# A change to a kernel

A Trainium2 kernel in Tile. Each change is traced through the code before it is run; then its result is given, and at the end why.

## The inputs

From the reference program:

~~~python
D_MODEL = 1024
BATCH = 1
SEQ = 256
DEPTH = 2
N_MIXERS = 2
N_POOL_LAYERS = (DEPTH + 1) // 2
N_GDN_LAYERS = DEPTH // 2
PLE_DIM = 256
D_FF = 4 * D_MODEL
POOL_WINDOWS = (2, 4, 8, 16)
N_POOL_GROUPS = len(POOL_WINDOWS)
POOL_GROUP = D_MODEL // N_POOL_GROUPS
GDN_HEADS = 8
GDN_HEAD_DIM = 128
GDN_KEY_DIM = GDN_HEADS * GDN_HEAD_DIM
GDN_VAL_DIM = GDN_HEADS * GDN_HEAD_DIM
GDN_CONV_DIM = 2 * GDN_KEY_DIM + GDN_VAL_DIM
GDN_IN_DIM = GDN_CONV_DIM + GDN_VAL_DIM + 2 * GDN_HEADS
CONV_WIDTH = 4
CHUNK = 64
DEEPNORM_ALPHA = (2.0 * DEPTH) ** 0.25
DEEPNORM_BETA = (8.0 * DEPTH) ** -0.25
LN_EPS = 1e-5
RMS_EPS = 1e-6
L2_EPS = 1e-6
DEPTH_2 = 1
HEAD_DIM = 64
N_NSA_HEADS = 8
N_NSA_KV = 2
NSA_GROUP = N_NSA_HEADS // N_NSA_KV
N_FOX_HEADS = 8
D_NSA = N_NSA_HEADS * HEAD_DIM
D_FOX = N_FOX_HEADS * HEAD_DIM
D_MIX = D_NSA + D_FOX
D_KV = N_NSA_KV * HEAD_DIM
D_PROJ = D_NSA + 6 * D_KV + 3 * N_NSA_HEADS + 3 * D_FOX + N_FOX_HEADS
CMP_BLOCK = 32
CMP_STRIDE = 16
TOP_K = 4
def setup_inputs(seed=0):
    out = dict(first_inputs(seed))
    for name, value in second_inputs(seed + 1).items():
        if name != "x":
            out[name + "_2"] = value
    return out
def setup_inputs(seed=0):
    import zlib
    import numpy as np
    out = dict(_drawn_inputs(seed))
    spreads = {}
    factors = {'gdn_norm_w': 4.139,
     'ple_gate_b': 6.258,
     'pe_cmp_k_2': 5.227,
     'b_router_2': 2.832,
     'b_up_2': 8.0,
     'b_down_2': 8.0,
     'ln_ple_2': 139.926,
     'ln_f_2': 22.457}
    for name, (base, spread) in spreads.items():
        noise = np.random.default_rng([zlib.crc32(name.encode()), seed]).standard_normal(out[name].shape)
        drawn = base * np.exp(spread * noise) if base else spread * noise
        out[name] = __import__('jax').numpy.asarray(drawn.astype(out[name].dtype))
    for name, factor in factors.items():
        out[name] = (out[name] * factor).astype(out[name].dtype)
    return out
~~~

## The kernel

This version passes the check below. Parts that the changes do not touch are left out, as marked.

~~~python
import ml_dtypes
import numpy as np
from contextlib import ExitStack
import concourse.bass as bass
import concourse.tile as tile
from concourse import mybir
from concourse.bass import ds
F32 = mybir.dt.float32
F32R = mybir.dt.float32r
BF16 = mybir.dt.bfloat16
I32 = mybir.dt.int32
AF = mybir.ActivationFunctionType
OP = mybir.AluOpType
AX = mybir.AxisListType
PSUM = bass.MemoryType.PSUM
P = 128
T = 256
D = 1024
FF = 4096
NK = D // P
# ... lines 21 to 25 left out
NE = 32
# ... lines 27 to 35 stand in the diff
    s = np.arange(T)
    band = np.zeros((4, T, T), np.float32)
    for g, w in enumerate(WINDOWS):
# ... lines 39 to 50 left out
        same = i[:, None] // (2 * b) == i[None, :] // (2 * b)
# ... lines 52 to 58 left out
    alibi = np.where(dist >= 0, -dist, -1e30)
# ... lines 60 to 77 left out
    rows = np.zeros((NE, 4 * NE), np.float32)
# ... lines 79 to 102 left out
    qn, kc, vc, ks, vs, kw, vw, gn, qf, kf, vf, ff = np.split(w, np.cumsum([512] + [128] * 6 + [24] + [512] * 3), 1)
    qn = qn.reshape(D, 2, 4, 64).transpose(0, 2, 1, 3).reshape(D, 512)
# ... lines 105 to 121 left out
def run_all(gen):
    for _ in gen:
        pass
# ... lines 125 to 135 left out
    live, more, filling = [], True, True
# ... lines 137 to 147 left out
        with tc.high_priority(offset=AHEAD):
            live = [c for c in live if next(c, c) is not c]
        yield
class Kernel:
    def __init__(self, ctx, tc, A, out, dbg=None):
        self.ctx, self.tc, self.nc, self.A, self.out = ctx, tc, tc.nc, A, out
        self.dbg = dbg or {}
    def pool(self, name, bufs=1, ctx=None, **kw):
        return (ctx or self.ctx).enter_context(self.tc.tile_pool(name=name, bufs=bufs, **kw))
    def dump(self, name, ap, view=None):
# ... lines 158 to 162 left out
    def bank(self):
        return self.ps.tile([P, 512], F32, tag="ps", name="ps")
    def acc(self):
        return self.pacc.tile([P, 512], F32, tag="acc", name="acc")
    def row(self, ap, eng=None):
        t = self.rows.tile([P, D], F32, tag="row", name="row")
        n = ap.shape[0]
        (eng or self.nc.gpsimd).dma_start(t[:, :n], ap.partition_broadcast(P))
        return t[:, :n]
    def plan(self):
        A, out = self.A, []
# ... lines 174 to 181 stand in the diff
                out += self.pieces(A["ple_gate_w"][i], n * 512)
            w2 = A["mlp_w2"][i].rearrange("(c p) d -> p c d", p=P)
            for c in range(FF // 512 + 1):
                if c < FF // 512:
                    out += self.pieces(A["mlp_w1"][i], c * 512)
# ... lines 187 to 192 left out
    def stream(self):
# ... lines 194 to 196 left out
        for i, ap in enumerate(plan):
            turn = i if i < 4 else (i - len(plan)) % 4
            a, b = ap.shape[1], ap.shape[2]
            raw = self.wraw.tile([P, 2048], F32, tag="wraw", name="wraw")
            r3 = raw[:, : a * b].rearrange("p (a b) -> p a b", b=b)
            nc.sync.dma_start(r3, ap)
            hi = self.wsp.tile([P, 2048], F32R, tag=f"whi{turn}", name="whi")
# ... lines 204 to 210 stand in the diff
            ready.append((h3, l3))
            del raw, r3, hi, lo, h3, l3
            if len(ready) == 3:
                yield ready.pop(0)
        while ready:
# ... lines 216 to 222 left out
        mm = self.nc.tensor.matmul
        mm(ps, lh, rh, start=start, stop=False)
        mm(ps, lh, rl, start=False, stop=False)
        mm(ps, ll, rh, start=False, stop=stop)
    def transpose_split(self, x_tok, tt, nk=NK, hi=None, lo=None):
# ... lines 228 to 234 left out
    def rsqrt(self, v, eps, scale=1.0, eng=None):
# ... lines 236 to 239 left out
        nc.vector.tensor_scalar(a, v, scale, eps, op0=OP.mult, op1=OP.add)
# ... lines 241 to 276 left out
        with self.tc.high_priority(offset=AHEAD):
# ... lines 278 to 290 left out
    def token_major_steps(self, pieces, n, xh, xl, evac, nk=NK, tts=(0, 1)):
        ws = [self.weights() for _ in range(pieces)]
        for tt in tts:
            ps = self.acc()
            k = 0
            for h3, l3 in ws:
                for j in range(h3.shape[1]):
                    t = slice(tt * P, (tt + 1) * P)
                    self.mm3(ps[:, :n], xh[:, k, t], xl[:, k, t], h3[:, j], l3[:, j], k == 0, k == nk - 1)
                    k += 1
                    if k % 2 == 0:
                        yield
            evac(tt, ps[:, :n])
# ... lines 304 to 306 left out
        ps = self.bank()[:n, :T]
# ... lines 308 to 311 left out
        ps = self.bank()[:, :2 * n]
        for tt in range(2):
            nc.tensor.transpose(ps[:, tt * n:(tt + 1) * n], y[:, tt * P:(tt + 1) * P], self.ident[:n, :n])
        return ps.rearrange("p (t c) -> p t c", t=2)
    def pieces(self, w, c0, n=512):
        k = 2048 // n
        v = w.rearrange("(k p) n -> p k n", p=P)
        return [v[:, i:i + k, c0:c0 + n] for i in range(0, v.shape[1], k)]
    def setup(self):
        nc, A = self.nc, self.A
        self.const = self.pool("const")
        self.small = self.pool("small", bufs=4)
        self.rows = self.pool("rows", bufs=2)
        self.ps = self.pool("ps", bufs=4, space=PSUM)
# ... lines 326 to 330 left out
        self.wsp = self.pool("wsp", ctx=self.dense, reuse_waits="tile")
        self.tp = self.pool("tp", bufs=3, ctx=self.dense, reuse_waits="tile")
        self.ident = self.const.tile([P, P], F32, name="ident")
# ... lines 334 to 338 left out
        nc, A = self.nc, self.A
# ... lines 340 to 344 left out
            brow = pp.tile([1, D], F32, name="brow")
            one = pp.tile([1, P], F32, name="one")
# ... lines 347 to 375 left out
    def tmp(self):
        return self.tp.tile([P, 512], F32, tag="tmp", name="tmp")
    def ple_proj(self, pT, pool):
        nc = self.nc
        raw = self.tmp().rearrange("p (k t) -> p k t", k=2)
# ... lines 381 to 384 left out
        h3, l3 = self.weights()
        out = [[self.acc(), self.acc()] for _ in range(2)]
        for tt in range(2):
# ... lines 388 to 394 left out
        nc, A = self.nc, self.A
# ... lines 396 to 416 left out
        nc, A = self.nc, self.A
# ... lines 418 to 455 left out
        for tt in range(2):
# ... lines 457 to 460 left out
        for tt in range(2):
# ... lines 462 to 465 left out
        nc, A = self.nc, self.A
        r = self.act.tile([P, 2, D], F32, name="r")
        x = self.act.tile([P, 2, D], F32, name="x")
        xh = self.act.tile([P, NK, T], F32R, name="xh")
        xl = self.act.tile([P, NK, T], F32R, name="xl")
        self.r, self.x, self.xh, self.xl = r, x, xh, xl
# ... lines 472 to 489 left out
        for tt in range(2):
# ... lines 491 to 495 left out
    def gdn_body(self, x, xh, xl, r, gp, ctx):
        nc, A = self.nc, self.A
        mm = nc.tensor.matmul
# ... lines 499 to 501 left out
        gmask = gp.tile([P, 3 * P], BF16, name="gmask")
# ... lines 503 to 529 left out
        for tt in range(2):
# ... lines 531 to 538 left out
        for tt in range(2):
# ... lines 540 to 553 left out
        for tt in range(2):
# ... lines 555 to 611 left out
        def inverse(hs, data, res):
# ... lines 613 to 639 left out
            X, XT = wide("X", 3, 32), wide("XT", 3, 32)
# ... lines 641 to 732 left out
        def zevac(n):
            def evac(tt, ps):
                d = zs[:, tt, n * 512:(n + 1) * 512]
                t = self.tmp()
                nc.scalar.activation(t, ps, AF.Tanh, scale=0.5)
                nc.vector.scalar_tensor_tensor(d, t, 1.0, ps, op0=OP.add, op1=OP.mult)
# ... lines 739 to 747 stand in the diff
            for tt in range(2):
                for i, h in enumerate(hs):
                    j = gp.tile([P, P], F32, tag="cw", name="junk", bufs=6)
                    nc.scalar.activation(j, o[:, tt, h * P:(h + 1) * P], AF.Square, accum_out=ss[:, tt, i:i + 1])
            rs = self.rsqrt(ss.rearrange("p t h -> p (t h)"), EPS, 1.0 / P)
# ... lines 753 to 763 left out
        data, done = {}, set()
        accs = []
        def outproj(ks):
            for tt in range(2):
                t = slice(tt * P, (tt + 1) * P)
                for n in range(2):
                    for k in ks:
                        h3, l3 = self.wo[k // 4 * 2 + n]
                        self.mm3(accs[tt * 2 + n], xh[:, k, t], xl[:, k, t], h3[:, k % 4], l3[:, k % 4], k == 0, k == NK - 1)
                        yield
# ... lines 774 to 779 stand in the diff
                    yield
                post([2 * b, 2 * b + 1])
                yield
                if b == 1:
                    accs.extend(self.acc() for _ in range(4))
# ... lines 785 to 790 left out
        def numbered(b):
            yield from chain([2 * b, 2 * b + 1], data)
            done.add(b)
        def chains():
            for b in range(4):
# ... lines 796 to 802 stand in the diff
                ns = slice(n * 512, (n + 1) * 512)
                self.addend(tt, n, x[:, tt, ns], ALPHA, accs[tt * 2 + n])
    def rms_norm(self, x, gain, y, n=D):
        nc = self.nc
        ss = self.small.tile([P, 1], F32, tag="ss1", name="ss1")
        nc.scalar.activation(y, x, AF.Square, accum_out=ss)
# ... lines 809 to 812 left out
            self.attention_body(h, xh, xl, u, hout, self.pool("at", ctx=ctx, reuse_waits="tile"))
    def attention_body(self, h, xh, xl, u, hout, ap):
        nc, A = self.nc, self.A
        mm = nc.tensor.matmul
        gp = nc.gpsimd
        def const(name, shape, dt=F32, src=None):
# ... lines 819 to 822 left out
        for tt in range(2):
# ... lines 824 to 832 left out
        alibi = const("c_alibi", [P, 3 * P], BF16)
        slope = const("c_slope", [P, 8 * P], BF16)
        gmask = const("c_gmask", [P, 3 * P], BF16)
        fcum = const("c_fcum", [P, T])
        bfg = const("b_fg", [P, 8], src=A["b_fg_2"].partition_broadcast(P))
        vf = ap.tile([P, 2, 512], F32, name="vf")
        vsw = ap.tile([P, 2, 256], F32, name="vsw")
        def keep(dst, eng):
            def evac(tt, ps):
# ... lines 842 to 848 stand in the diff
            self.split(gf, gh, gl)
            pg = self.narrow(gh, gl, xh, xl)
            nc.scalar.activation(gates, pg[:, :, :24], AF.Tanh, scale=0.5)
            nc.vector.tensor_scalar(gates, gates, 0.5, 0.5, op0=OP.mult, op1=OP.add)
# ... lines 853 to 856 left out
            nc.vector.tensor_tensor(e, e, f, op=OP.min)
# ... lines 858 to 868 stand in the diff
                if n % 2 == 0:
                    wf = self.weights()
                h4, l4 = [x[:, n % 2].rearrange("p (k c) -> p k c", c=P) for x in wf]
                ps = self.acc()[:, :T]
                for k in range(NK):
# ... lines 874 to 880 stand in the diff
        def compress(i):
            src = feat[6 + i]
# ... lines 883 to 911 left out
            else:
                xr = ap.tile([P, 8, NC], F32, name="xr")
                nc.vector.tensor_copy(xr.rearrange("p (g r) c -> p g r c", g=2),
                                      x.rearrange("p (g c) -> p g c", g=2).unsqueeze(2).to_broadcast([P, 2, 4, NC]))
                ps = self.bank()[:8 * NC, :64]
                mm(ps, xr.rearrange("p h c -> p (h c)"), w2[1], start=True, stop=True)
                nc.vector.tensor_mul(vcd.rearrange("p (h d) -> p h d", d=64), cdiag.rearrange("p (h d) -> p h d", d=64),
                                     ps.unsqueeze(1).to_broadcast([8 * NC, 8, 64]))
            yield
        sums = ap.tile([P, 4, 2, 8], F32, name="sums")
        on = ap.tile([P, 2, 512], F32, name="on")
        of = ap.tile([P, 2, 512], F32, name="of")
        g4 = gates.rearrange("p t (h i) -> p t h i", i=3)
        def qn(hd, tt):
            g = hd // 4
            return feat[2 + hd % 4][g * 64:g * 64 + 64, tt * P:(tt + 1) * P]
        def finish(b, part, ps):
            tts, hds = part
            nt, nh = tts.stop - tts.start, hds.stop - hds.start
            c = ap.tile([P, 8], F32, tag="coef", name="coef", bufs=4).rearrange("p (t h) -> p t h", t=nt)
            nc.vector.reciprocal(c, sums[:, b, tts, hds])
            dst = (of if b == 3 else on)[:, tts].rearrange("p t (h d) -> p t h d", d=64)[:, :, hds]
            src = ps.rearrange("p (t h d) -> p t h d", t=nt, d=64)
            if b < 3:
                nc.vector.tensor_mul(c, c, g4[:, tts, hds, b])
            c = c.unsqueeze(3).to_broadcast([P, nt, nh, 64])
            if b in (1, 3):
                nc.vector.tensor_mul(dst, src, c)
            else:
                t = self.tmp().rearrange("p (t h d) -> p t h d", t=nt, d=64)
                nc.vector.tensor_mul(t, src, c)
                nc.gpsimd.tensor_add(dst, dst, t)
        def compressed():
            s = ap.tile([P, 16, NC], F32, name="cs")
            s2 = s.rearrange("p h c -> p (h c)")
            for g in range(2):
                ps = self.bank()[:, :8 * NC].rearrange("p (t h c) -> p t h c", t=2, h=4)
                for tt in range(2):
                    for hd in range(4):
# ... lines 951 to 971 left out
            for tt in range(2):
                ps = self.acc()
                mm(ps, cT[:, tt * P:(tt + 1) * P], vcd, start=True, stop=True)
                finish(0, (slice(tt, tt + 1), slice(0, 8)), ps)
# ... lines 976 to 1034 stand in the diff
        gn = self.rows.tile([P, D], F32, tag="row", name="row")
        gp.dma_start(gn[:, :512], A["gn_nsa_2"].partition_broadcast(P))
        gp.dma_start(gn[:, 512:], A["gn_fox_2"].partition_broadcast(P))
        squares = ap.tile([P, 2, 2, 2], F32, name="squares")
        wo = {}
        def mixed(part, src, g):
            cs = slice(g * 256, g * 256 + 256)
            us = slice(part * 512 + g * 256, part * 512 + g * 256 + 256)
            with self.tc.high_priority(offset=AHEAD):
                nc.vector.tensor_mul(u[:, :, us], src[:, :, cs], gn[:, us].unsqueeze(1).to_broadcast([P, 2, 256]))
                for tt in range(2):
                    junk = ap.tile([P, 256], BF16, tag="junk", name="junk", bufs=1)
                    nc.scalar.activation(junk, src[:, tt, cs], AF.Square, accum_out=squares[:, part, tt, g:g + 1])
                ps = self.bank().rearrange("p (k t) -> p k t", k=2)
                for k in range(2):
                    for tt in range(2):
                        c = us.start + k * P
                        nc.tensor.transpose(ps[:, k, tt * P:(tt + 1) * P], u[:, tt, c:c + P], self.ident)
                ks = slice(part * 4 + g * 2, part * 4 + g * 2 + 2)
                self.split(ps, xh[:, ks], xl[:, ks])
        def factor(part):
            with self.tc.high_priority(offset=AHEAD):
                ss = self.small.tile([P, 2], F32, tag="ss2", name="ss2")
# ... lines 1058 to 1070 left out
        def add(part, tt, accs, rs):
            for n in range(2):
                ns = slice(n * 512, (n + 1) * 512)
                nc.vector.scalar_tensor_tensor(hout[:, tt, ns], accs[n], rs[:, tt:tt + 1], (hout if part else h)[:, tt, ns],
                                               op0=OP.mult, op1=OP.add)
# ... lines 1076 to 1112 left out
        self.dump_tok("fox", of)
    def groups(self):
        wide = [(i, P) for i in range(1, NWIDE)]
        half = [(i, 64) for i in range(NWIDE, NWIDE + NHALF)]
# ... lines 1117 to 1127 stand in the diff
            self.ring, self.places = self.pool("ring", ctx=ctx, reuse_waits="tile"), list(range(NRING))
            self.experts_body(h, u, xh, xl, self.pool("mo", ctx=ctx, reuse_waits="tile"))
    def ring_tile(self, src, dt=F32, keep=False):
        i = self.places.pop(0)
        if not keep:
            self.places.append(i)
        t = self.ring.tile([P, 2048], dt, tag=f"ring{i}", name="ring")
        if src is not None:
            self.nc.sync.dma_start(t.rearrange("p (a b) -> p a b", b=src.shape[2]), src)
        return t
    def expert_pieces(self, e):
        A = self.A
# ... lines 1140 to 1148 left out
        nc, A, mo = self.nc, self.A, self.mo
        mm = nc.tensor.matmul
        gp = nc.gpsimd
        def const(name, shape, dt=F32, src=None):
# ... lines 1153 to 1155 left out
        def tile(name, shape, dt=F32):
            return ro.tile(shape, dt, name=name)
# ... lines 1158 to 1160 left out
        rows = const("c_rows", [P, 4 * NE])
# ... lines 1162 to 1166 left out
        zero, one = tile("zero", [P, NE]), tile("one", [P, NE])
        nc.vector.memset(zero, 0.0)
        nc.vector.memset(one, 1.0)
        for tt in range(2):
# ... lines 1171 to 1175 left out
                junk = ro.tile([P, D], BF16, tag="junk", name="junk", bufs=1)
# ... lines 1177 to 1195 left out
        with self.tc.high_priority(offset=AHEAD):
# ... lines 1197 to 1217 left out
        for tt in range(2):
            mm(ps2[:, :NE], ones, Mb[:, tt], start=tt == 0, stop=tt == 1)
        for tt in range(2):
# ... lines 1221 to 1227 left out
        nc.vector.reduce_sum(rk, krow, axis=AX.X)
# ... lines 1229 to 1237 left out
        nc.vector.reduce_max(most, spill, axis=AX.X)
# ... lines 1239 to 1241 left out
        for j, src in enumerate((code, W)):
# ... lines 1243 to 1264 left out
        for tt in range(2):
            self.split(u[:, tt], self.xp[0][:, tt], self.xp[1][:, tt])
        return ids, over, perm, codes, ws, spare, turned[:, 1]
    def gather(self, pt, n, xg):
        nc = self.nc
        for k0 in range(0, NK, 2):
# ... lines 1271 to 1276 left out
            nc.scalar.copy(xg[:, k0:k0 + 2, :n], ps[:, :2 * n].rearrange("p (k s) -> p k s", k=2))
    def mid(self):
        return self.ps.tile([P, 512], F32, tag="ps", name="mid")
# ... lines 1280 to 1286 stand in the diff
        nc.vector.tensor_mul(g, g, s)
        nc.vector.scalar_tensor_tensor(l, l, 1.0, g, op0=OP.add, op1=OP.mult)
# ... lines 1289 to 1295 stand in the diff
        nc = self.nc
        n = Y.shape[1]
        yh = self.mo.tile([P, 512], F32R, tag="yh", name="yh", bufs=2)[:, :n]
        yl = self.mo.tile([P, 512], F32R, tag="yl", name="yl", bufs=2)[:, :n]
        nc.scalar.activation(yh, Y, AF.Copy, scale=w)
        nc.vector.scalar_tensor_tensor(yl, Y, w, yh.bitcast(F32), op0=OP.mult, op1=OP.subtract)
# ... lines 1302 to 1318 left out
        ps = self.mid()
        for tt in range(2):
            nc.tensor.transpose(ps[:, tt * P:(tt + 1) * P], p[:, tt], self.ident)
        for tt in range(2):
            nc.tensor.matmul(ps[:, T:T + 1], p[:, tt], w[:, tt], start=tt == 0, stop=tt == 1)
        turn = self.mo.tile([P, T], F32R, tag="turn", name="turn", bufs=2)
        nc.scalar.copy(turn, ps[:, :T])
        ww = self.mo.tile([P, 1], F32, tag="ww", name="ww", bufs=2)
        nc.vector.tensor_copy(ww, ps[:, T:T + 1])
        return turn, ww
    def wide_expert(self, h, xg, bias, tiles, slots, before=None, between=None):
        nc = self.nc
        mm = nc.tensor.matmul
        up = [self.acc() for _ in range(4)]
        for j in range(4):
            bias(up[j], j, slice(0, P))
        for k in range(NK):
# ... lines 1336 to 1342 stand in the diff
        aT = [self.swiglu(up[i], up[2 + i]) for i in range(2)]
        Y = [self.mid(), self.mid()]
# ... lines 1345 to 1349 left out
        turn, ww = slots()
        for n in range(2):
            self.scatter(h, Y[n], ww, turn, [slice(0, P)], [n])
    def half_expert(self, h, xg, bias, tiles, slots, before=None, between=None):
        nc = self.nc
        mm = nc.tensor.matmul
        half = [slice(0, 64), slice(64, P)]
        G, L = self.acc(), self.acc()
# ... lines 1358 to 1367 left out
        aT = self.swiglu(G, L)
        Y = self.mid()
# ... lines 1370 to 1374 left out
        turn, ww = slots()
        self.scatter(h, Y, ww, turn, half, [0, 1])
    def quarter_expert(self, h, xg, bias, tiles, slots, before=None, between=None, after=None):
        nc = self.nc
        mm = nc.tensor.matmul
        part = [slice(32 * j, 32 * j + 32) for j in range(4)]
        U = self.mid() if after else self.acc()
# ... lines 1382 to 1392 left out
        aT = self.swiglu(U[:, :256], U[:, 256:])
        Y = self.mid()[:, :256]
        for f in range(8):
            if f % 2 == 0:
                if before:
                    before(NK + f // 2)
                t = next(tiles).rearrange("p (a b) -> p a b", a=2)
            for j in range(4):
# ... lines 1401 to 1409 stand in the diff
        self.mo = mo
        tiles = {0: [self.ring_tile(p) for p in self.expert_pieces(0)]}
        gctx = ExitStack()
        gx = self.pool("gx", ctx=gctx, reuse_waits="tile")
# ... lines 1414 to 1421 left out
            nc.gpsimd.dma_start(bup4[qs].rearrange("e (a c) -> e a c", a=2), bu[:, :, q])
# ... lines 1423 to 1429 stand in the diff
                nc.vector.tensor_scalar(p[:, tt, :P], iota, code[:, tt, 0:1], None, op0=OP.is_equal)
# ... lines 1431 to 1448 left out
        def prepare_group(group):
            p, xg = slots()
            out, n = [], 0
            for e, cap in group:
                for tt in range(2):
                    nc.vector.tensor_scalar(p[:, tt, n:n + cap], iota[:, :cap], codes[:, tt, e:e + 1], None, op0=OP.is_equal)
                out.append((e, cap, p[:, :, n:n + cap].bitcast(F32), xg[:, :, n:n + cap]))
                n += cap
            self.gather(p[:, :, :n], n, xg)
# ... lines 1458 to 1464 stand in the diff
                    ps = self.acc()
                    for k in range(2):
                        mm(ps, pT[:, k, tt * P:(tt + 1) * P], w[:, k, n * 512:(n + 1) * 512], start=k == 0, stop=k == 1)
                    nc.scalar.copy(u[:, tt, n * 512:(n + 1) * 512], ps)
# ... lines 1469 to 1475 left out
            bd = self.rows.tile([P, D], F32, tag="row", name="bdown")
# ... lines 1477 to 1483 left out
        done = 0
# ... lines 1485 to 1525 left out
        rows = self.row(A["ln_f_2"])
# ... lines 1527 to 1532 left out
    def overflow(self, h, over, spare, iota, ctx, again):
        nc, tc, A = self.nc, self.tc, self.A
        mm = nc.tensor.matmul
        ov = self.pool("ov", ctx=ctx)
        one = ov.tile([P, P], F32, name="one")
        nc.vector.memset(one, 1.0)
        left = nc.values_load(over[0:1, 0:1], min_val=0, max_val=T)
        with tc.If(left > 0):
            with tc.For_i(0, NE, 1) as e:
                cw = ov.tile([P, 2, 2], F32, name="cw")
# ... lines 1543 to 1549 stand in the diff
                    p = ov.tile([P, 2, P], F32R, name="po")
                    xg = ov.tile([P, NK, P], F32, name="xo")
                    code = ov.tile([P, 2], F32, name="code1")
# ... lines 1553 to 1555 left out
                    self.gather(p, P, xg)
                    turned = self.turned(p.bitcast(F32), cw[:, :, 1:2])
                    def bias(out, q, rows):
                        b = slice(32 * q, 32 * q + 1)
# ... lines 1560 to 1568 stand in the diff
        nc = self.nc
        for tt in range(2):
            ss = self.small.tile([P, 2], F32, tag="ss2", name="ss2")
# ... lines 1572 to 1591 left out
class Gate:
    def __init__(self, kern, h, wg, pool, gx):
        self.kern, self.h, self.wg, self.pool = kern, h, wg, pool
        nc, A = kern.nc, kern.A
# ... lines 1596 to 1599 left out
        self.mask = pool.tile([P, 4], F32, name="lmask")
# ... lines 1601 to 1607 stand in the diff
    def product(self, pool, xT):
        kern, nc = self.kern, self.kern.nc
        for tt in range(2):
            for n in range(2):
                ns = slice(n * 512, (n + 1) * 512)
                v = pool.tile([P, 512], F32, tag="lv", name="lv")
                nc.vector.tensor_mul(v, self.h[:, tt, ns], self.lp[:, ns])
                ps = kern.mid()
                for k in range(4):
                    nc.tensor.transpose(ps[:, k * P:(k + 1) * P], v[:, k * P:(k + 1) * P], kern.ident)
                nc.scalar.copy(xT[:, n * 4:n * 4 + 4, tt * P:(tt + 1) * P], ps.rearrange("p (k t) -> p k t", k=4))
                yield
        for k in range(NK):
            for tt in range(2):
                for n in range(2):
                    nc.tensor.matmul(self.accs[tt * 2 + n], xT[:, k, tt * P:(tt + 1) * P], self.wg[k // 2][:, k % 2, n * 512:(n + 1) * 512],
                                     start=k == 0, stop=self.left == 0 and k == NK - 1)
                if not (k == 0 and tt == 0):
# ... lines 1626 to 1632 stand in the diff
        mm = nc.tensor.matmul
        if self.left == 1:
            run_all(self.steps)
        self.left -= 1
        ts = self.pool.tile([P, 4, T], F32R, tag="lturn", name="lturn")
        nc.vector.tensor_mul(ts, turn.bitcast(F32).unsqueeze(1).to_broadcast([P, 4, T]), self.mask.unsqueeze(2).to_broadcast([P, 4, T]))
        y = self.pool.tile([P, 256], F32, tag="ly", name="ly")
        nc.vector.scalar_tensor_tensor(y, Y, ww, self.quarters, op0=OP.mult, op1=OP.mult)
        pt = kern.mid()[:, :256]
        for c in range(2):
# ... lines 1643 to 1648 stand in the diff
            for q in range(4):
                mm(z[32 * q:32 * q + 32], yt[:, s], self.wg[k // 2][:, k % 2, q * 256:(q + 1) * 256], start=k == 0, stop=k == NK - 1,
                   tile_position=(0, 32 * q))
        zs = [self.pool.tile([P, 256], F32R, tag=f"lz{i}", name=f"lz{i}") for i in range(2)]
        kern.split(z, *zs)
        for q in range(4):
            for tt in range(2):
                o = self.accs[tt * 2 + q // 2][:, q % 2 * 256:q % 2 * 256 + 256]
                for i, x in enumerate(zs):
                    mm(o, ts[:, q, tt * P:(tt + 1) * P], x, start=False, stop=self.left == 0 and q % 2 == 1 and i == 1)
    def finish(self):
        kern, nc = self.kern, self.kern.nc
        self.out = kern.ring_tile(None, keep=True).rearrange("p (t d) -> p t d", t=2)
        self.sigmoid()
    def sigmoid(self):
        kern, nc = self.kern, self.kern.nc
        ss = kern.small.tile([P, 2], F32, tag="ss2", name="ss2")
        for tt in range(2):
            nc.scalar.activation(self.out[:, tt], self.h[:, tt], AF.Square, accum_out=ss[:, tt:tt + 1])
        rs = kern.rsqrt(ss, EPS, 1.0 / D)
        for tt in range(2):
            for n in range(2):
                nc.scalar.activation(self.out[:, tt, n * 512:(n + 1) * 512], self.accs[tt * 2 + n], AF.Sigmoid, scale=rs[:, tt:tt + 1])
# ... lines 1672 to 1678 stand in the diff
    with ExitStack() as ctx:
# ... lines 1680 to 1685 left out
    A = {n: nc.dram_tensor(n, a.shape, mybir.dt.from_np(a.dtype), kind="ExternalInput").ap() for n, a in arrays.items()}
# ... lines 1687 to 1691 left out
~~~

## The check

Each version is built for the chip and then run in the instruction-level simulator with its race detector on. The run must end, and the outputs must be finite and agree with the reference within bounds. A version can fail by a data race, a semaphore race, a deadlock, NaN or inf, wrong values, a read of memory that it has not written, or a refusal by the build. The simulator fills memory that was never written with NaN and refuses most reads of bytes that still belong to an earlier tile. Tile gives a tile its slot at its first write; tiles of one tag take their slots in the order in which the code first writes them, while other ready work may be reordered; a deadlock over slots is found when the kernel is built.

## Change 1, to the kernel above

~~~diff
--- before.py
+++ after.py
@@ -27,9 +27,8 @@
 NWIDE = 7
 NHALF = 9
 NLATE = 4
-PACE = 2
 FE = 1024
-NRING = 12
+NRING = 14
 AHEAD = 2000
 def constants():
     c = {}
@@ -174,8 +173,7 @@
         for i in range(2):
             if i == 1:
                 out += [A["g_wqkv"][n:n + 2].rearrange("n p k c -> p n (k c)") for n in range(0, 24, 2)]
-                z = self.pieces(A["g_wz"], 0) + self.pieces(A["g_wz"], 512)
-                out = out[:-12] + z + out[-12:] + z
+                out = out + self.pieces(A["g_wz"], 0) + self.pieces(A["g_wz"], 512)
                 out += [p for pair in zip(self.pieces(A["g_wout"], 0), self.pieces(A["g_wout"], 512)) for p in pair]
             out.append(A["ple_proj"][i].rearrange("(k p) d -> p k d", p=P))
             for n in range(2):
@@ -204,7 +202,9 @@
             lo = self.wsp.tile([P, 2048], F32R, tag=f"wlo{turn}", name="wlo")
             h3 = hi[:, : a * b].rearrange("p (a b) -> p a b", b=b)
             l3 = lo[:, : a * b].rearrange("p (a b) -> p a b", b=b)
-            nc.scalar.copy(h3, r3)
+            for i in range(2):
+                c = slice(i * 1024, (i + 1) * 1024)
+                nc.scalar.copy(hi[:, c], raw[:, c])
             for i in range(2):
                 c = slice(i * 1024, (i + 1) * 1024)
                 nc.vector.tensor_sub(lo[:, c], raw[:, c], hi[:, c].bitcast(F32))
@@ -739,9 +739,8 @@
                 d3 = d.rearrange("p (h e) -> p h e", e=P)
                 nc.gpsimd.tensor_mul(d3, d3, normw.unsqueeze(1).to_broadcast([P, 4, P]))
             return evac
-        def zproj(tt):
-            for n in range(2):
-                yield from self.token_major_steps(2, 512, xh, xl, zevac(n), tts=(tt,))
+        def zproj(n):
+            yield from self.token_major_steps(2, 512, xh, xl, zevac(n))
         def post(hs):
             nh = len(hs)
             ss = gp.tile([P, 2, nh], F32, tag="ss", name="ss", bufs=2)
@@ -774,6 +773,7 @@
         def fill():
             for b in range(4):
                 yield from project([2 * b, 2 * b + 1], data)
+            yield from zproj(0)
             yield from zproj(1)
             for b in range(4):
                 while b not in done:
@@ -796,7 +796,6 @@
                 while 2 * b + 1 not in data:
                     yield None
                 yield numbered(b)
-        run_all(zproj(0))
         run_all(pipeline(self.tc, fill(), chains(), 3))
         for tt in range(2):
             for n in range(2):
@@ -842,7 +841,16 @@
                 (nc.scalar.copy if eng else nc.vector.tensor_copy)(dst[:, tt], ps)
             return evac
         gates = ap.tile([P, 2, 24], F32, name="gates")
-        crow = ap.tile([8, T], F32, name="crow")
+        crow = ap.tile([64, 2, T], F32R, name="crow")
+        nc.gpsimd.memset(crow.bitcast(F32), 0.0)
+        parity = ap.tile([64, 2], F32, name="parity")
+        which = ap.tile([64, 4], F32R, name="which")
+        rest = ap.tile([64, T], F32R, name="rest")
+        nc.gpsimd.memset(which.bitcast(F32), 0.0)
+        for r in (slice(0, 8), slice(32, 40)):
+            nc.vector.reduce_sum(parity[r], self.ident[r, r].rearrange("p (j i) -> p i j", i=2), axis=AX.X)
+            pair = self.ident[r, r].rearrange("p (j i) -> p i j", i=2)
+            nc.vector.tensor_add(which[r], pair[:, 0], pair[:, 1])
         def gating():
             gh = ap.tile([P, NK, 32], F32R, name="gh")
             gl = ap.tile([P, NK, 32], F32R, name="gl")
@@ -858,11 +866,20 @@
             nc.scalar.activation(e, e, AF.Exp)
             self.log1p(e, v, w)
             nc.vector.scalar_tensor_tensor(f, f, 0.0, e, op0=OP.min, op1=OP.subtract)
-            psc = self.bank()[:8, :T]
-            mm(psc, f[:, 0], fcum, start=True, stop=False)
-            mm(psc[:, P:], f[:, 1], fcum[:, :P], start=False, stop=True)
-            nc.scalar.copy(crow, psc)
-        feat = [ap.tile([P, T], F32, name=f"feat{n}") for n in range(16)]
+            psc = self.bank()[:64, :T]
+            for r in (slice(0, 8), slice(32, 40)):
+                mm(psc[r], f[:, 0], fcum, start=True, stop=False, tile_position=(0, r.start))
+                mm(psc[r, P:], f[:, 1], fcum[:, :P], start=False, stop=True, tile_position=(0, r.start))
+            a, b = slice(0, 8), slice(32, 40)
+            for i in range(2):
+                one = parity[:, i:i + 1]
+                nc.scalar.activation(crow[a, i], psc[a], AF.Copy, scale=one[a])
+                nc.scalar.activation(rest[b], psc[b], AF.Copy, scale=one[b])
+                nc.vector.scalar_tensor_tensor(crow[b, i], psc[b], one[b], rest[b].bitcast(F32), op0=OP.mult, op1=OP.subtract)
+        keys = (0, 1, 8, 9, 10, 11)
+        feat = [ap.tile([P, 2, T] if n in keys else [P, T], F32, name=f"feat{n}") for n in range(16)]
+        for n in keys:
+            nc.gpsimd.memset(feat[n], 0.0)
         made, done = set(), set()
         def features(ns):
             for n in ns:
@@ -874,7 +891,11 @@
                     self.mm3(ps, h4[:, k], l4[:, k], xh[:, k], xl[:, k], k == 0, k == NK - 1)
                     if k % 4 == 3:
                         yield
-                (nc.scalar.copy if n % 2 else nc.vector.tensor_copy)(feat[n], ps)
+                if n in keys:
+                    nc.scalar.copy(feat[n][:64, 0], ps[:64])
+                    nc.vector.tensor_copy(feat[n][64:, 1], ps[64:])
+                else:
+                    (nc.scalar.copy if n % 2 else nc.vector.tensor_copy)(feat[n], ps)
                 made.add(n)
         kcT = ap.tile([P, NC], F32, name="kcT")
         vcd = ap.tile([8 * NC, 512], F32, name="vcd")
@@ -976,59 +997,66 @@
             done.add(0)
         def causal(b):
             acc = {}
-            def scores(hd):
-                ps = self.bank()
+            def heads(j):
+                return (2 * j, 2 * j + 1) if b == 3 else (j, j + 4)
+            def scores(j):
+                q, k = (feat[12 + j], feat[8 + j]) if b == 3 else (feat[2 + j], feat[b - 1])
+                pss = [self.bank()[:, :2 * n].rearrange("p (i t) -> p i t", i=2) for n in (P, T)]
+                for tt, o in enumerate(pss):
+                    n = (tt + 1) * P
+                    mm(o, q[:, tt * P:n], k[:, :, :n], start=True, stop=False)
+                    if b < 3:
+                        for i, hd in enumerate(heads(j)):
+                            mm(o[:, i], slope[:, hd * P:(hd + 1) * P], alibi[:, tt * P:tt * P + n], start=False, stop=i == 1)
+                    else:
+                        mm(o, which[:, j:j + 1].to_broadcast([64, P]), crow[:, :, :n], start=False, stop=False)
+                        mm(o[:, :, n - P:], gmask[:, 2 * P:], fmask.unsqueeze(1).to_broadcast([P, 2, P]), start=False, stop=True)
+                m = ap.tile([P, 2, 2], F32, tag="m", name="m", bufs=4)
                 for tt in range(2):
-                    o, n = (ps[:, :P], P) if tt == 0 else (ps[:, P:3 * P], T)
-                    t = slice(tt * P, (tt + 1) * P)
-                    if b < 3:
-                        g = hd // 4
-                        mm(o, qn(hd, tt), feat[b - 1][g * 64:g * 64 + 64, :n], start=True, stop=False)
-                        mm(o, slope[:, hd * P:(hd + 1) * P], alibi[:, tt * P:tt * P + n], start=False, stop=True)
-                    else:
-                        j, p0 = hd // 2, hd % 2 * 64
-                        mm(o, feat[12 + j][p0:p0 + 64, t], feat[8 + j][p0:p0 + 64, :n], start=True, stop=False)
-                        mm(o, self.ident[:8, hd:hd + 1].to_broadcast([8, P]), crow[:, :n], start=False, stop=False)
-                        mm(o[:, n - P:], gmask[:, 2 * P:], fmask, start=False, stop=True)
-                m = ap.tile([P, 2], F32, tag="m", name="m", bufs=4)
-                nc.vector.reduce_max(m[:, 0:1], ps[:, :P], axis=AX.X)
-                nc.vector.reduce_max(m[:, 1:2], ps[:, P:3 * P], axis=AX.X)
+                    nc.vector.reduce_max(m[:, tt], pss[tt], axis=AX.X)
                 nc.vector.tensor_scalar(m, m, -0.125, None, op0=OP.mult)
-                p = ap.tile([P, 3 * P], F32, tag="p", name="p", bufs=3)
-                nc.scalar.activation(p[:, :P], ps[:, :P], AF.Exp, bias=m[:, 0:1], scale=0.125, accum_out=sums[:, b, 0, hd:hd + 1])
-                nc.scalar.activation(p[:, P:], ps[:, P:3 * P], AF.Exp, bias=m[:, 1:2], scale=0.125, accum_out=sums[:, b, 1, hd:hd + 1])
-                return p
+                out = []
+                for i, hd in enumerate(heads(j)):
+                    p = ap.tile([P, 3 * P], F32, tag="p", name="p", bufs=4)
+                    for tt, o in enumerate((p[:, :P], p[:, P:])):
+                        nc.scalar.activation(o, pss[tt][:, i], AF.Exp, bias=m[:, tt, i:i + 1], scale=0.125, accum_out=sums[:, b, tt, hd:hd + 1])
+                    out.append(p)
+                return out
             def turn(p):
                 pt = self.bank()
                 for i in range(3):
                     nc.tensor.transpose(pt[:, i * P:(i + 1) * P], p[:, i * P:(i + 1) * P], self.ident)
-                pT = ap.tile([P, 3 * P], F32, tag="pT", name="pT", bufs=3)
+                pT = ap.tile([P, 3 * P], F32, tag="pT", name="pT", bufs=4)
                 nc.scalar.copy(pT[:, :P], pt[:, :P])
                 nc.vector.tensor_copy(pT[:, P:], pt[:, P:3 * P])
                 return pT
             def values(hd, pT):
+                g = hd // 4
                 if hd % 4 == 0:
-                    acc[0] = self.acc()
-                vs = vf[:, :, hd * 64:hd * 64 + 64] if b == 3 else vsw[:, :, (b - 1) * P + hd // 4 * 64:(b - 1) * P + hd // 4 * 64 + 64]
-                o = [acc[0][:, tt * 256 + hd % 4 * 64:tt * 256 + hd % 4 * 64 + 64] for tt in range(2)]
+                    acc[g] = self.acc()
+                vs = vf[:, :, hd * 64:hd * 64 + 64] if b == 3 else vsw[:, :, (b - 1) * P + g * 64:(b - 1) * P + g * 64 + 64]
+                o = [acc[g][:, tt * 256 + hd % 4 * 64:tt * 256 + hd % 4 * 64 + 64] for tt in range(2)]
                 mm(o[0], pT[:, :P], vs[:, 0], start=True, stop=True)
                 mm(o[1], pT[:, P:2 * P], vs[:, 0], start=True, stop=False)
                 mm(o[1], pT[:, 2 * P:], vs[:, 1], start=False, stop=True)
                 if hd % 4 == 3:
-                    finish(b, (slice(0, 2), slice(hd - 3, hd + 1)), acc.pop(0))
+                    finish(b, (slice(0, 2), slice(hd - 3, hd + 1)), acc.pop(g))
                     if b == 3:
-                        mixed(1, of, hd // 4)
-                        done.add(8 + hd // 4)
+                        mixed(1, of, g)
+                        done.add(8 + g)
             a = t = None
-            for hd in list(range(8)) + [None, None]:
-                na = (hd, scores(hd)) if hd is not None else None
+            for j in list(range(4)) + [None, None]:
+                na = scores(j) if j is not None else None
                 yield
-                nt = (a[0], turn(a[1])) if a else None
-                yield
-                if t:
-                    values(*t)
+                nt = []
+                for i in range(2):
+                    if a:
+                        nt.append((heads(j - 1 if j is not None else 3)[i], turn(a[i])))
+                    yield
+                    if t:
+                        values(*t[i])
+                    yield
                 a, t = na, nt
-                yield
             done.add(b)
         fmask = ap.tile([P, P], BF16, name="fmask")
         gp.dma_start(fmask, A["c_fmask"])
@@ -1117,11 +1145,10 @@
         quart = [(i, 32) for i in range(NWIDE + NHALF, NE)]
         last, quart = [quart[-NLATE:]], quart[:-NLATE]
         out = [[(0, P)]]
-        while quart or half:
-            g = []
-            for part in (quart, wide or half, quart, half):
-                g += [part.pop(0)] if part else []
-            out.append(g)
+        while quart:
+            out.append([part.pop(0) for part in (quart, half, quart)])
+            out += [[wide.pop(0)]] if wide else []
+        out += [half[i:i + 2] for i in range(0, len(half), 2)]
         return out + last
     def experts(self, h, u, xh, xl):
         with ExitStack() as ctx:
@@ -1280,7 +1307,7 @@
     def swiglu(self, G, L):
         nc = self.nc
         n = G.shape[1]
-        g, s, l = [self.mo.tile([P, 512], F32, tag=t, name=t, bufs=2)[:, :n] for t in ("sg", "ss", "sl")]
+        g, s, l = [self.mo.tile([P, 512], F32, tag="sg", name=t, bufs=4)[:, :n] for t in ("sg", "ss", "sl")]
         nc.vector.tensor_scalar(g, G, 7.0, None, op0=OP.min)
         nc.scalar.activation(s, g, AF.Sigmoid, scale=1.702)
         nc.vector.tensor_scalar(l, L, 7.0, -7.0, op0=OP.min, op1=OP.max)
@@ -1289,7 +1316,7 @@
         pt = self.mid()
         for i in range(n // P):
             nc.tensor.transpose(pt[:, i * P:(i + 1) * P], l[:, i * P:(i + 1) * P], self.ident)
-        aT = self.mo.tile([P, 4, P], F32, tag="aT", name="aT", bufs=3)
+        aT = self.mo.tile([P, 4, P], F32, tag="aT", name="aT", bufs=2)
         nc.scalar.copy(aT.rearrange("p a b -> p (a b)")[:, :n], pt[:, :n])
         return aT
     def scatter(self, h, Y, w, turn, rows, parts):
@@ -1336,7 +1363,7 @@
             if before:
                 before(k)
             w = next(tiles)
-            for j in range(4):
+            for j in (0, 2, 1, 3):
                 mm(up[j], xg[:, k], w[:, j * 512:(j + 1) * 512], start=False, stop=k == NK - 1)
         if between:
             between()
@@ -1401,9 +1428,10 @@
                 mm(Y[part[j]], aT[:, f % 2, part[f // 2]], t[:, f % 2, j * 256:(j + 1) * 256], start=f == 0, stop=f == 7,
                    tile_position=(0, 32 * j))
         turn, ww = slots()
+        more = after(Y, turn, ww) if after else iter(())
+        next(more, None)
         self.scatter(h, Y, ww, turn, part, range(4))
-        if after:
-            after(Y, turn, ww)
+        run_all(more)
     def experts_body(self, h, u, xh, xl, mo):
         nc, A = self.nc, self.A
         mm = nc.tensor.matmul
@@ -1423,7 +1451,7 @@
         groups = self.groups()
         ready, start = [], []
         def slots():
-            return gx.tile([P, 2, 256], F32R, tag="p", name="p", bufs=2), gx.tile([P, NK, 256], F32, tag="xg", name="xg", bufs=2)
+            return gx.tile([P, 2, P], F32R, tag="p", name="p", bufs=2), gx.tile([P, NK, P], F32, tag="xg", name="xg", bufs=2)
         def first(code, W):
             p, xg = slots()
             for tt in range(2):
@@ -1458,7 +1486,7 @@
             return out
         def ple():
             w = self.ring_tile(A["w_ple_2"].rearrange("(k p) d -> p k d", p=P)).rearrange("p (k d) -> p k d", k=2)
-            pT = mo.tile([P, 512], F32, tag="sg", name="p2T", bufs=2).rearrange("p (k t) -> p k t", k=2)
+            pT = mo.tile([P, 512], F32, tag="sg", name="p2T", bufs=4).rearrange("p (k t) -> p k t", k=2)
             nc.gpsimd.dma_start(pT, A["p2T"].rearrange("(k p) t -> p k t", p=P))
             for tt in range(2):
                 for n in range(2):
@@ -1543,7 +1571,7 @@
                 with nc.allow_non_contiguous_dma(reason="one expert's codes and weights"):
                     for tt in range(2):
                         nc.sync.dma_start(cw[:, tt], spare[ds(e, 1), :, tt * P:(tt + 1) * P].rearrange("e a p -> p (e a)"))
-                brow = ov.tile([P, 512], F32, name="brow")
+                brow = ov.tile([P, 512], F32, tag="lv", name="brow")
                 for q in range(4):
                     nc.sync.dma_start(brow[32 * q:32 * q + 1], A["b_up_2"][ds(e, 1), q * 512:(q + 1) * 512])
                 for r in range(2):
@@ -1560,9 +1588,7 @@
                         mm(out[rows], one[b], brow[b], start=True, stop=False, tile_position=(32 * q, 0))
                     def tiles():
                         for src in self.expert_pieces(e):
-                            t = ov.tile([P, 2048], F32, tag="wo", name="wo", bufs=2)
-                            nc.sync.dma_start(t.rearrange("p (a b) -> p a b", b=src.shape[2]), src)
-                            yield t
+                            yield self.ring_tile(src)
                     self.wide_expert(h, xg, bias, tiles(), lambda: turned)
             again(ov)
     def tail(self, h, u, s, lf, o, sq):
@@ -1601,7 +1627,7 @@
         nc.vector.memset(self.mask, 0.0)
         for q in range(4):
             nc.vector.memset(self.mask[32 * q:32 * q + 32, q:q + 1], 1.0)
-        xT = gx.tile([P, NK, 256], F32, tag="xg", name="xT", bufs=2)
+        xT = kern.ring_tile(None, keep=True).rearrange("p (k t) -> p k t", k=NK)
         self.accs = [kern.acc() for _ in range(4)]
         self.left, self.turn = NLATE, 0
         self.steps = self.product(pool, xT)
@@ -1626,7 +1652,7 @@
                     yield
     def step(self, k):
         self.turn += 1
-        if self.turn <= 6 or self.turn % PACE == 0:
+        if self.turn <= 12 or self.turn % 2 == 0:
             next(self.steps, None)
     def add(self, Y, turn, ww):
         kern, nc = self.kern, self.kern.nc
@@ -1643,6 +1669,7 @@
             nc.tensor.transpose(pt[:, c * P:(c + 1) * P], y[:, c * P:(c + 1) * P], kern.ident)
         yt = self.pool.tile([P, 256], F32, tag="lt", name="lt")
         nc.scalar.copy(yt, pt)
+        yield
         z = kern.mid()[:, :256]
         for k in range(NK):
             s = slice(k % 2 * P + k // 2 * 32, k % 2 * P + k // 2 * 32 + 32)
@@ -1672,7 +1699,7 @@
         self.accs = None
     def again(self, pool):
         self.accs = [self.kern.acc() for _ in range(4)]
-        run_all(self.product(pool, pool.tile([P, 2048], F32, tag="wo", name="xT", bufs=2).rearrange("p (k t) -> p k t", k=NK)))
+        run_all(self.product(pool, self.kern.ring_tile(None).rearrange("p (k t) -> p k t", k=NK)))
         self.sigmoid()
         return self.out
 def emit(tc, A, out, dbg=None):
~~~

### Trace

1. Hunks in order.
- Constants: `PACE` goes, `NRING` 12 to 14.
- `plan`: `g_wz` pieces listed once, after `g_wqkv`.
- `stream`: the hi copy is made in two 1024-column halves.
- `zproj(n)`: covers both token tiles; `fill` runs it for n = 0, 1; the early `run_all(zproj(0))` goes.
- Attention setup: `crow` becomes [64,2,T] F32R; `parity`, `which`, `rest` are new.
- `gating`: `psc` on 64 partitions, two column tiles.
- `feat`: six key tiles are [P,2,T], zeroed, half filled.
- `causal`: head pairs, two banks per score, `p` and `pT` at 4 buffers.
- `groups`: groups no wider than 128.
- `swiglu`: one tag `sg` of 4; `aT` 2 buffers.
- `wide_expert`: j order 0,2,1,3.
- `quarter_expert`: `after` becomes a generator around `scatter`.
- `slots` halved; `ple` takes `sg` with 4 buffers.
- `overflow`: `brow` under `lv`, weights from the ring.
- Gate: `xT` from the ring, step pace, a yield in `add`, `again` from the ring.

2. Weight order. `g_wz` gives 2 pieces per n (K=1024, k=4), so 4 in all. Consumption is 12 `g_wqkv` pieces through `project`, then `zproj(0)` takes 2, `zproj(1)` takes 2, then `g_wout`; the list has that order. The plan is 4 shorter, so `(i - len(plan)) % 4` keeps the turn of each common tail piece. Holding 2 pieces across both `tts`: after the second pop two more are ready, which makes four distinct turns. `post` reads `zs` after both projections in `fill`. The order holds.

3. `stream` reads all of `raw[:, c]`. Could a piece be shorter than 2048? The unchanged subtraction reads the same 2048 columns of `raw` and `hi`, and printed pieces have a*b = 2048. Both halves of `hi` are now written before it.

4. `parity` and `which`. For r = 0:8, `ident[r, r]` viewed as "p i j" summed over j gives 1 where p%2 == i. `pair[:,0]+pair[:,1]` gives 1 where p//2 == j. For 32:40 the diagonal block is the same. `parity` is written only on these rows and read only as `one[a]`, `one[b]`. `which` is zero elsewhere by its memset. Both inputs of the add start in one quadrant.

5. `gating`. `psc[r]` lies at partitions 0:8 and 32:40 with `tile_position=(0, r.start)`, which matches the output's start partition. The Trainium skill's PSUM page says `first_mm` clears the bank for the written quadrants only, so the second `start=True` leaves quadrant 0 alone. `psc[r, P:]` then adds onto set bits. Only written rows of `psc` are read.

6. `crow` values. `crow[a, i]` is the rounded masked row; `rest[b]` rounds the copy on 32:40; `crow[b, i]` is the remainder. `which` has 1 for both rows 2j+i and 32+2j+i, so the K=64 product gives hi+lo for head 2j+i. Zero rows 8:32 and 40:64 come from the memset, so no NaN enters. `rest` is overwritten for i=1 after the subtraction of i=0, a WAR that Tile tracks. The subtraction takes a single PSUM tensor.

7. Key tiles. `feat[n][:64, 0]` and `feat[n][64:, 1]` are filled, the other halves remain zero. For b=3, `feat[8+j]` contracted with `feat[12+j]` over 128 partitions gives head 2j in i=0 and 2j+1 in i=1. For b=1,2, `feat[2+j]` against `feat[b-1]` gives j and j+4, matching `heads`. Printed `qn` and `compress` touch feats 2 to 7, which keep their shape.

8. Score banks. tt=0: o is [P,2,128], 256 columns; tt=1: [P,2,256], 512 columns, exactly one bank. The first matmul covers the whole o with start; slope or `crow` and mask add within it. For b<3 only i=1 carries stop. Does the missing stop on i=0 matter? The skill states `last_mm` behaves as 0x0. `reduce_max` gives [P,2] into `m[:, tt]`, and the Exp bias `m[:, tt, i:i+1]` matches.

9. Loop of `causal`. j=0: `a` is None, `nt` empty. j=1: scores(1), turn of pair 0 with heads(0). j=2: scores(2), turn pair 1, values pair 0. First None: turn pair 3 with heads(3), values pair 2. Second None: `a` None, values pair 3. `p`: pairs 0 and 1 fill four slots; pair 2 is written after the transposes of pair 0. `pT`: at most three live of four. Accumulators: two for b<3, each closed at hd 3 and 7.

10. Could slots deadlock across chains? If two `causal` generators interleaved at once, A0 and B0 would fill all four `p` slots, and A1 and B1 would hold all four `ps` banks before turn(A0) obtains one: a cycle. One generator alone does not have this. How many run together is decided in lines left out, so this remains open, a possible fault without a printed line to prove it.

11. `groups`. 6 wide, 9 half, 16 quarter with 4 late. Six trips take 2 quarters and 1 half (128 columns) and one wide each; 3 halves remain as groups of 128 and 64; the last is 4x32 = 128. `slots` with P columns fits every group and `first`.

12. Space in the expert phase, per partition: ring +2x8 KiB = +16; `p` -2, `xg` -8, swiglu 12 to 8 = -4, `aT` -2. Net 0. `ov` loses 16 KiB of `wo`. The attention pool grows by roughly 11 KiB (keys 6, `crow`/`rest` 2, `p`/`pT` 3); its total cannot be formed.

13. `sg` with 4 buffers: g1, s1, l1, g2; s2 needs a slot, and s1 frees one after the `tensor_mul` of the first call, which depends on nothing later. `aT`: wide holds 2 of 2; the next expert writes after the Y matmuls. No cycle.

14. Ring: `keep=True` for `xT` takes one place, with two added, so rotation has one more than before. `xT` is 8x256 = 2048 columns. `again` takes a place that rotates and its product writes all of it. `brow` shares `lv`, but its readers precede the first `v`.

15. `quarter_expert`: `next(more)` runs `add` to the copy of `yt`; `scatter` follows; `run_all` does `z` and the accumulation. Does `scatter` into `h` spoil the product? Its h reads are the first four steps, taken within the first late expert's twelve `before` calls. By turn 12 more steps than earlier have run, so the accs have been started before the first `add`. What is passed as `after` is left out.

16. Weighing: every printed value, shape and order agrees. The riskiest new access is `mm(o, which[:, j:j+1].to_broadcast([64, P]), crow[:, :, :n], ...)`, closed by the two memsets and the hi/lo writes. The open risks are a slot cycle if causal chains overlap, and attention space. The forecast is a pass.

Verdict before the run: it passes the check (chance of passing: 76 in 100).

### Result

The version deadlocked.

~~~text
DeadlockException: Deadlock detected!
Tile bdown_9558 (needed by I-9559, InstDMACopy from kernel.py::1505) is waiting for a slot of tag 'row' of pool 'rows' (bufs=2); all of that tag's slots are held by row_6708, row_8282.
Tile ps_7444 (needed by I-7445, InstMatmult from kernel.py::972) is waiting for a slot of tag 'ps' (without tag= or offset=, a tile's tag is its name) of pool 'ps' (bufs=4); all of that tag's slots are held by ps_7392, ps_7393, ps_7425, ps_7426.
Tile p_7404 (needed by I-7405, InstActivation from kernel.py::1022) is waiting for a slot of tag 'p' (without tag= or offset=, a tile's tag is its name) of pool 'at' (bufs=4); all of that tag's slots are held by p_7207, p_7210, p_7237, p_7240.
Tile whi_7903 (needed by I-7905, InstTensorCopy from kernel.py::207) is waiting for a slot of tag 'whi3' of pool 'wsp' (bufs=1); all of that tag's slots are held by whi_7322.
If the tiles on a line above must be live at the same time, raise bufs= for their tag or give some of them another tag.
  line 1715, in kernel: with tile.TileContext(nc) as tc:
~~~

## Trying a fix

Step 10 found this: `p_7404` of the Exp at line 1022 lacks a slot while p_7207, p_7210, p_7237, p_7240 await `turn`, and ps_7392, ps_7393, ps_7425, ps_7426 keep all banks, so ps_7444 waits too. Each chain must issue its turns before its next scores.

~~~diff
--- before.py
+++ after.py
@@ -1047,14 +1047,14 @@
             a = t = None
             for j in list(range(4)) + [None, None]:
-                na = scores(j) if j is not None else None
-                yield
                 nt = []
                 for i in range(2):
+                    if t:
+                        values(*t[i])
+                    yield
                     if a:
                         nt.append((heads(j - 1 if j is not None else 3)[i], turn(a[i])))
                     yield
-                    if t:
-                        values(*t[i])
-                    yield
+                na = scores(j) if j is not None else None
+                yield
                 a, t = na, nt
             done.add(b)
~~~

A chain now keeps two `p` and two `pT` tiles, so two chains fit the four slots of each tag, and each release stands earlier in the code than the write that needs it. No space is added. Three causal chains at once would still exceed four slots, though two banks should stay free for turns. The two accumulators of a chain with b < 3, and faults the scheduler never reached, remain the main risks. Chance of passing: 70 in 100.

The patched version passed the check.

The run confirms that tracing the turns of a pair before the next scores breaks the cycle; the patched version was not run on a chip. It cures the fault and keeps the head pairs, but gives up scoring one pair ahead of `turn`. "Each chain must issue its turns before its next scores" is too strong: `bufs=6` on `p` is another place to mend. Moving `values` ahead of `turn` was not tested alone. How many causal chains run at once is set in lines left out. The patch counts on two, and the message bears that out: it shows two pairs of `p` held and two pairs of score banks held.

## Why change 1 failed

By the check's stated rule, tiles of one tag are first written in code order. A wait for a slot is therefore safe when its release, and what that release needs, stand earlier in the code. When the release stands later, the wait is safe only if the releasing step can still get its own tiles, here a bank for `turn`. The tag `p` carries no `b`, so all `causal` generators share it.

Before the change a `scores` call took one bank and one of three `p` tiles. Two chains that scored ahead held two banks at most for their scores and left two for other steps, `turn` among them.

On a chip. The build stops while the instructions are being ordered, so no program exists and nothing reaches a chip.

The trace in hindsight. Step 10 wrote down this kind of cycle, "A0 and B0 would fill all four `p` slots, and A1 and B1 would hold all four `ps` banks", and then left it open; step 16 forecast a pass over it. Its sentence "every printed value, shape and order agrees" was false for the order of `scores` and `turn` in the loop. Step 9 had counted `p` and `pT` for one generator, although both tags are shared.

The printed code spoke for overlap. `causal` is full of bare `yield`s and ends in `done.add(b)`, and the driver advances every chain in one pass with `live = [c for c in live if next(c, c) is not c]`. The gated-delta part passes `3` to `pipeline`.

The change doubled what one `scores` call takes, in banks and in `p` tiles, while it raised `p` from 3 to 4 and left the bank pool at `bufs=4`. The patched version keeps those sizes and changes the order in the loop, so the order was worth tracing beside the counts.

To carry over. When a generator that runs beside copies of itself takes more tiles per step, count every shared tag over all live copies, and check that a bank remains for the step that frees the tiles they wait on, or that this step stands earlier in the code.
